# A change to a kernel

A Trainium2 kernel in raw Bass. Each change is traced through the code before it is run; then its result is given, and at the end why.

## The inputs

From the reference program:

~~~python
D_MODEL = 1024
BATCH = 1
SEQ = 512
DEPTH = 2
GRID_W = 64
CTX_LEN = 256
EPS = 1e-6
N_MOD = 6
FNET_GROUPS = 4
FNET_GROUP_DIM = 128
FNET_WIDTH = FNET_GROUPS * FNET_GROUP_DIM
SSD_HEADS = 16
SSD_HEAD_DIM = 64
SSD_INNER = SSD_HEADS * SSD_HEAD_DIM
SSD_GROUPS = 4
SSD_STATE = 128
SSD_CONV = 5
SSD_CHUNK = 128
SSD_CONV_DIM = SSD_INNER + 2 * SSD_GROUPS * SSD_STATE
EVEN_IN = FNET_WIDTH + SSD_INNER + SSD_CONV_DIM + 2 * SSD_HEADS
EVEN_OUT = FNET_WIDTH + SSD_INNER
MLA_HEADS = 16
MLA_NOPE = 64
MLA_ROPE = 32
MLA_QK = MLA_NOPE + MLA_ROPE
MLA_V = 64
MLA_Q_LORA = 384
MLA_KV_LORA = 256
ODD_IN = MLA_Q_LORA + MLA_KV_LORA + MLA_ROPE
ROPE_THETA = 10000.0
Q_BLOCK = 128
PEER_HEADS = 8
PEER_KEYS = 128
PEER_EXPERTS = PEER_KEYS * PEER_KEYS
PEER_QDIM = 256
PEER_TOPK = 16
PEER_TOKEN_BLOCK = 128
kernel_name = "hybrid_fnet_ssd_mla_peer_dit_block"
~~~

The reference program's inputs, by name, type and shape:

~~~text
x: float32 [1, 512, 1024]
c: float32 [1, 1024]
ctx: float32 [1, 256, 1024]
c_ctx: float32 [1024]
l0_w_ada: float32 [1024, 6144]
l0_b_ada: float32 [6144]
l0_norm1: float32 [1024]
l0_w_in: float32 [1024, 3616]
l0_conv_w: float32 [5, 2048]
l0_conv_b: float32 [2048]
l0_dt_bias: float32 [2, 16]
l0_a_log: float32 [2, 16]
l0_d_skip: float32 [2, 16]
l0_ssd_norm: float32 [1024]
l0_w_out: float32 [1536, 1024]
l0_norm2: float32 [1024]
l0_peer_wq: float32 [1024, 2048]
l0_peer_keys: float32 [8, 2, 128, 128]
l0_peer_u: float32 [16384, 1024]
l0_peer_v: float32 [16384, 1024]
l1_w_ada: float32 [1024, 6144]
l1_b_ada: float32 [6144]
l1_norm1: float32 [1024]
l1_w_dqkv: float32 [1024, 672]
l1_q_a_norm: float32 [384]
l1_kv_a_norm: float32 [256]
l1_w_uq: float32 [384, 1536]
l1_w_ukv: float32 [256, 2048]
l1_q_norm: float32 [96]
l1_k_norm: float32 [96]
l1_w_o: float32 [1024, 1024]
l1_norm2: float32 [1024]
l1_peer_wq: float32 [1024, 2048]
l1_peer_keys: float32 [8, 2, 128, 128]
l1_peer_u: float32 [16384, 1024]
l1_peer_v: float32 [16384, 1024]
~~~

## The kernel

This version passes the check below. Parts that the changes do not touch are left out, as marked.

~~~python
from contextlib import ExitStack
import concourse.bass as bass
from concourse import mybir
F32 = mybir.dt.float32
BF16 = mybir.dt.bfloat16
U32 = mybir.dt.uint32
ALU = mybir.AluOpType
ACT = mybir.ActivationFunctionType
AX_X = mybir.AxisListType.X
P = 128
D = 1024
KD = D // P
LAT, CTX = 512, 256
TL, TC = LAT // P, CTX // P
TT = TL + TC
TOK = LAT + CTX
EPS = 1e-6
GROUPS, GDIM = 4, 128
FW = GROUPS * GDIM
HEADS, HD = 16, 64
INNER = HEADS * HD
SG, SN = 4, 128
HG = HEADS // SG
GW = HG * HD
# ... lines 25 to 28 left out
MH, NOPE, ROPE, MV = 16, 64, 32, 64
QK = NOPE + ROPE
QL, KVL = 384, 256
ODD_IN = QL + KVL + ROPE
PH, PK, PQ, TOPK = 8, 128, 256, 16
EXPERTS = PK * PK
LOWEST = -3.0e38
C_ID, C_TRI, C_ONE, C_DFT, C_IOTA = 0, 128, 384, 512, 1024
C_WORDS = 1040
# ... lines 38 to 45 stand in the diff
SLOT = 4096
HO = RO + 3 * SLOT
L0 = HO + KD * TOK
MISC = L0 + 24576
WORDS = 53208
COND_O = MISC + 1536
GP = 4 * 512
def up(sig, n=1):
    sig["total"] += n
    return n
def at(sig, n):
    return sig["base"] + n
def signal(core, name):
    if name not in core["signals"]:
        core["signals"][name] = {"sem": core["ctx"].enter_context(core["nc"].semaphore(name)),
                                 "base": 0, "total": 0}
    return core["signals"][name]
# ... lines 63 to 65 left out
def view(core, start, *shape):
    n = 1
    for s in shape:
        n *= s
    v = core["sb"][:, start:start + n]
    if len(shape) == 2:
        v = v.rearrange("p (a b) -> p a b", b=shape[1])
    if len(shape) == 3:
        v = v.rearrange("p (a b c) -> p a b c", b=shape[1], c=shape[2])
    return v
# ... lines 76 to 79 left out
def ring_plan(core, chunks, slots=3):
    plan = []
# ... lines 82 to 87 left out
def bcast(ap, n):
    return ap.unsqueeze(2).to_broadcast([ap.shape[0], ap.shape[1], n])
# ... lines 90 to 99 left out
SCALES = {0: (1, 0), 2: (4, 1)}
def ada_columns(dve, core, layer, g, bank, done):
# ... lines 102 to 105 left out
                    turned).then_inc(done["sem"], up(done))
    if g in SCALES:
        part, n = SCALES[g]
        c2 = mod[:, part * KD:(part + 1) * KD, :]
        dve.wait_ge(done["sem"], done["total"])
        dve.scalar_tensor_tensor(out=c2, in0=c2, scalar=1.0, in1=bcast(norms[:, n, :], 2),
                                 op0=ALU.add, op1=ALU.mult).then_inc(done["sem"], up(done))
def gate_rows(core, layer, kind, cond):
    return core["gates"][layer, kind, cond:cond + 1, :].to_broadcast([P, D])
def front_stage(core, d):
# ... lines 116 to 118 left out
    bias = view(core, L0 + 8 * GP, 512)
# ... lines 120 to 125 left out
    ss = view(core, MISC, TT)
    rstd = view(core, MISC + 8, TT)
    mod = view(core, S_MOD, 6, 2 * KD)
    shift, scale = (mod[:, n, :].rearrange("p (k c) -> p k c", c=2) for n in range(2))
    w_in = d["l0_w_in"].rearrange("(k p) n -> p k n", p=P)
    cl = signal(core, "condition_loaded")
    const = signal(core, "constants_loaded")
# ... lines 133 to 137 left out
    mm = signal(core, "ada_product_done")
    ro = signal(core, "ada_rows_out")
    tc = signal(core, "ada_rows_turned")
    cm = signal(core, "ada_columns_ready")
    sq = signal(core, "norm_squares_summed")
# ... lines 143 to 147 left out
    with nc.Block() as block:
# ... lines 149 to 155 left out
                             w_in[:, :, W_IN_STARTS[c]:W_IN_STARTS[c] + 512]).then_inc(wf[c]["sem"], up(wf[c], 16))
        @block.gpsimd
        def _(pool):
            pool.memset(view(core, COND_O, KD * 32), 0.0).then_inc(zero["sem"], up(zero))
        @block.scalar
        def _(act):
            act.dma_start(x[:, 0:TL, :], d["x"].rearrange("(t p) n -> p t n", p=P)
                          ).then_inc(xl[0]["sem"], up(xl[0], 16))
            act.dma_start(x[:, TL:TT, :], d["ctx"].rearrange("(t p) n -> p t n", p=P)
                          ).then_inc(xl[1]["sem"], up(xl[1], 16))
# ... lines 166 to 172 stand in the diff
            for t in range(TT):
                if t in (0, TL):
                    act.wait_ge(xl[t // TL]["sem"], at(xl[t // TL], 16))
                if t:
                    act.wait_ge(sq["sem"], sq["total"])
                act.activation(squares, x[:, t, :], ACT.Square,
                               accum_out=ss[:, t:t + 1]).then_inc(sq["sem"], up(sq))
            act.wait_ge(own["sem"], at(own, 1))
            act.activation(rstd, ss, ACT.Sqrt).then_inc(root["sem"], up(root))
            act.wait_ge(cm["sem"], at(cm, 2))
            for t in range(TT):
                c = 0 if t < TL else 1
                act.wait_ge(tr["sem"], at(tr, t + 1))
                for k in range(KD // 2):
                    i = act.activation(ht[:, k, t * P:(t + 1) * P],
                                       pair(core, 2 * (t % 2))[:, k * P:(k + 1) * P], ACT.Identity,
                                       bias=shift[:, k, c:c + 1], scale=scale[:, k, c:c + 1])
                i.then_inc(cola["sem"], up(cola))
# ... lines 191 to 194 left out
                    dve.wait_ge(tr["sem"], at(tr, t - 1))
                dve.tensor_scalar(xn[:, t % 2, :], x[:, t, :], rstd[:, t:t + 1], None,
                                  ALU.mult).then_inc(own["sem"], up(own))
            dve.wait_ge(sq["sem"], at(sq, TT))
            dve.tensor_scalar(ss, ss, 1.0 / D, EPS, ALU.mult, ALU.add).then_inc(own["sem"], up(own))
            dve.wait_ge(root["sem"], at(root, 1))
            dve.reciprocal(rstd, rstd).then_inc(own["sem"], up(own))
            dve.wait_ge(own["sem"], own["total"])
            rows(0)
            rows(1)
            dve.wait_ge(const["sem"], at(const, 64))
            dve.wait_ge(mm["sem"], at(mm, 1))
            dve.tensor_tensor(row, core["ps"][:, 4, :], bias, ALU.add).then_inc(ro["sem"], up(ro))
            dve.wait_ge(tc["sem"], at(tc, 1))
            ada_columns(dve, core, 0, 0, 5, cm)
            dve.wait_ge(cm["sem"], at(cm, 2))
            for t in range(TT):
                c = 0 if t < TL else 1
                dve.wait_ge(tr["sem"], at(tr, t + 1))
# ... lines 214 to 218 left out
                i.then_inc(colv["sem"], up(colv))
# ... lines 220 to 224 left out
                pe.wait_ge(own["sem"], at(own, t + 3))
                if t >= 2:
                    pe.wait_ge(cola["sem"], at(cola, t - 1))
                    pe.wait_ge(colv["sem"], at(colv, t - 1))
# ... lines 229 to 231 left out
                i.then_inc(tr["sem"], up(tr))
            pe.wait_ge(silu["sem"], at(silu, 1))
            for k in range(KD):
                pe.wait_ge(ws[k]["sem"], at(ws[k], 16))
                i = ada_slice(pe, core, slices[k], k, 4)
            i.then_inc(mm["sem"], up(mm))
            pe.wait_ge(const["sem"], at(const, 64))
            turn(0)
            turn(1)
            pe.wait_ge(ro["sem"], at(ro, 1))
            ada_turn(pe, core, row, 5).then_inc(tc["sem"], up(tc))
# ... lines 243 to 246 left out
FT_O = L0
ZS_O = FT_O + GROUPS * TOK
BC_O = ZS_O + TT * INNER
XS_O = BC_O + 2 * SG * TOK
BR_O = XS_O + TT * INNER
# ... lines 252 to 259 left out
def dt_arrays(core):
    return [view(core, DT_O + i * DT_W, TT, 2 * HEADS) for i in range(5)]
def project_stage(core, d):
# ... lines 263 to 265 left out
    zs = view(core, ZS_O, TT, INNER)
    bct = view(core, BC_O, 2 * SG, TOK)
    xs = view(core, XS_O, TT, INNER)
    br = view(core, BR_O, TT, SG * SN)
    cw = view(core, S_CW, 16, TAPS)
    cb = view(core, S_CW + 80, 16)
    rows_in = view(core, S_ROWS, 5, 32)
    DT, EAC, NAC, TOE, CD = dt_arrays(core)
    T0, T1, DTA, ACS = (view(core, MISC + i * DT_W, TT, 2 * HEADS) for i in range(4))
    flat = lambda v: v.rearrange("p a b -> p (a b)")
    tri = view(core, C_TRI, 2, P)
# ... lines 277 to 282 stand in the diff
    acc = [view(core, RO + 2 * SLOT + 2 * SEG, SEG), view(core, RO + 2 * SLOT + 3 * SEG, SEG)]
    sil = [view(core, MISC, TOK), view(core, MISC + TOK, TOK)]
# ... lines 285 to 295 stand in the diff
    ev = signal(core, "project_banks_read")
    cv = signal(core, "conv_step")
# ... lines 298 to 300 left out
    ld = signal(core, "ssd_rows_loaded")
# ... lines 302 to 304 left out
    pr = signal(core, "ssd_prepare_dve")
# ... lines 306 to 309 left out
    NF, NU = GROUPS, UT
    NR = 12
    with nc.Block() as block:
        @block.sync
        def _(sp):
# ... lines 315 to 325 stand in the diff
            sp.wait_ge(so["sem"], at(so, 16))
            sp.dma_start(view(core, SPLIT_O, 2 * TOK)[0:8 * SPLITS, :].bitcast(BF16),
                         d["splits"].rearrange("s (e h) n -> (s e) (h n)", h=HG)
                         ).then_inc(sl["sem"], up(sl, 16))
# ... lines 330 to 332 left out
                pool.memset(pad[b], 0.0).then_inc(zero["sem"], up(zero))
        @block.tensor
        def _(pe):
            def turn(u):
                v = u - NF
                pe.wait_ge(si["sem"], at(si, v + 1))
                if v >= 2:
                    pe.wait_ge(rw["sem"], at(rw, v - 1))
# ... lines 341 to 344 left out
                i.then_inc(tr["sem"], up(tr))
            for u in range(NU):
                s, sig, v = plan[u // 4]
                if u % 4 == 0:
                    pe.wait_ge(sig["sem"], v)
                if u >= 2:
                    pe.wait_ge(ev["sem"], at(ev, u - 1))
                wt = view(core, RO + s * SLOT, KD, 512)
                o = pair(core, 2 * (u % 2))
                for a, b in ((0, LAT), (LAT, TOK)):
                    for k in range(KD):
                        i = pe.matmul(o[:, a:b], wt[:, k, (u % 4) * P:(u % 4 + 1) * P], ht[:, k, a:b],
                                      start=(k == 0), stop=(k == KD - 1))
# ... lines 358 to 371 stand in the diff
            for c in range(6, 8):
                s, sig, v = plan[c]
                pe.wait_ge(sig["sem"], v)
                wt = view(core, RO + s * SLOT, KD, 512)
                for t in range(TT):
                    pe.wait_ge(ev["sem"], at(ev, NU + n - 3 if n >= 4 else NU))
                    for k in range(KD):
                        i = pe.matmul(core["ps"][:, n % 4, :], ht[:, k, t * P:(t + 1) * P],
                                      wt[:, k, :], start=(k == 0), stop=(k == KD - 1))
                    i.then_inc(mm["sem"], up(mm))
                    if n == 1:
                        pe.wait_ge(de["sem"], at(de, 2))
                        pe.wait_ge(pr["sem"], at(pr, 1))
# ... lines 385 to 387 left out
                        i.then_inc(ds["sem"], up(ds))
                    if n == 4:
                        pe.wait_ge(pr["sem"], at(pr, 5))
# ... lines 391 to 393 left out
                                  stop=True).then_inc(sm["sem"], up(sm))
                    if n == 7:
                        pe.wait_ge(pr["sem"], at(pr, 6))
                        for u in range(TT):
                            i = pe.transpose(pair(core, 4)[0:32, u * P:(u + 1) * P], ACS[:, u, :], ident(core))
                        i.then_inc(at_["sem"], up(at_))
# ... lines 400 to 404 left out
                act.wait_ge(cv["sem"], at(cv, TAPS * (v + 1)))
                if v < 8:
                    if v >= 2:
                        act.wait_ge(tr["sem"], at(tr, v - 1))
# ... lines 409 to 413 left out
                               ACT.Silu).then_inc(si["sem"], up(si))
            act.wait_ge(zero["sem"], at(zero, 2))
            for u in range(NU):
                act.wait_ge(mm["sem"], at(mm, u + 1))
                o = pair(core, 2 * (u % 2))
                if u < NF:
                    act.activation(ft[:, u, :], o[:, 0:TOK], ACT.Copy).then_inc(ev["sem"], up(ev))
# ... lines 421 to 423 left out
                    act.wait_ge(cv["sem"], at(cv, TAPS * (v - 1)))
                act.activation(pad[v % 2][:, 2:2 + LAT], o[:, 0:LAT], ACT.Copy)
                act.activation(pad[v % 2][:, CO + 2:CO + 2 + CTX], o[:, LAT:TOK],
                               ACT.Copy).then_inc(ev["sem"], up(ev))
# ... lines 428 to 431 left out
                act.wait_ge(mm["sem"], at(mm, NU + b + 1))
                act.activation(part[:, n0:n1], core["ps"][:, 4 + b, 0:n1 - n0], ACT.Copy).then_inc(de["sem"], up(de))
            act.wait_ge(ld["sem"], at(ld, 16))
            act.activation(rows_in[:, 3, :], rows_in[:, 1, :], ACT.Exp).then_inc(ex["sem"], up(ex))
            for n in range(2 * TT):
                act.wait_ge(mm["sem"], at(mm, NU + n + 3))
                c, t = divmod(n, TT)
                act.activation(zs[:, t, c * 512:(c + 1) * 512], core["ps"][:, n % 4, :],
                               ACT.Silu).then_inc(ev["sem"], up(ev))
                if n == 1:
                    act.wait_ge(pr["sem"], at(pr, 3))
                    act.activation(flat(T1), flat(T1), ACT.Exp).then_inc(ex["sem"], up(ex))
                    act.wait_ge(ex["sem"], ex["total"])
                    act.activation(flat(T1), flat(T1), ACT.Ln, bias=1.0).then_inc(ex["sem"], up(ex))
                if n == 4:
                    act.wait_ge(pr["sem"], at(pr, 9))
                    act.activation(flat(EAC), flat(ACS), ACT.Exp).then_inc(ex["sem"], up(ex))
                    act.activation(flat(TOE), flat(TOE), ACT.Exp).then_inc(ex["sem"], up(ex))
                    act.activation(flat(CD), flat(CD), ACT.Exp).then_inc(ex["sem"], up(ex))
        @block.vector
        def _(dve):
            W = SEG - 4
            def rows(v):
                dve.wait_ge(tr["sem"], at(tr, v + 1))
                o = (xs[:, :, v * P:(v + 1) * P] if v < 8 else br[:, :, (v - 8) * P:(v - 7) * P])
                dve.tensor_copy(o, pair(core, 4 + 2 * (v % 2))[:, 0:TOK].rearrange(
                    "p (t n) -> p t n", n=P)).then_inc(rw["sem"], up(rw))
            dve.wait_ge(taps_in["sem"], at(taps_in, 16))
            for v in range(NU - NF):
                dve.wait_ge(ev["sem"], at(ev, NF + v + 1))
                if v >= 2:
                    dve.wait_ge(si["sem"], at(si, v - 1))
                a = acc[v % 2]
                dve.tensor_scalar(a[:, 0:W], pad[v % 2][:, 0:W], cw[:, v, 0:1], cb[:, v:v + 1],
                                  ALU.mult, ALU.add).then_inc(cv["sem"], up(cv))
                for j in range(1, TAPS):
                    dve.wait_ge(cv["sem"], cv["total"])
                    dve.scalar_tensor_tensor(out=a[:, 0:W], in0=pad[v % 2][:, j:j + W],
                                             scalar=cw[:, v, j:j + 1], in1=a[:, 0:W],
                                             op0=ALU.mult, op1=ALU.add).then_inc(cv["sem"], up(cv))
# ... lines 472 to 474 left out
                              ALU.add).then_inc(pr["sem"], up(pr))
            dve.wait_ge(ld["sem"], at(ld, 16))
            dve.wait_ge(ds["sem"], at(ds, 1))
            dve.wait_ge(tr["sem"], at(tr, NR))
            dve.tensor_tensor(T0, core["ps"][:, 6, 0:DT_W].rearrange("p (a b) -> p a b", b=32),
                              rows_in[:, 0:1, :].to_broadcast([P, TT, 32]), ALU.add).then_inc(pr["sem"], up(pr))
            dve.wait_ge(pr["sem"], pr["total"])
            dve.scalar_tensor_tensor(out=flat(T1), in0=flat(T0), scalar=-1.0, in1=flat(T0),
                                     op0=ALU.mult, op1=ALU.min).then_inc(pr["sem"], up(pr))
            dve.wait_ge(ex["sem"], at(ex, 3))
            dve.scalar_tensor_tensor(out=flat(DT), in0=flat(T0), scalar=0.0, in1=flat(T1),
                                     op0=ALU.max, op1=ALU.add).then_inc(pr["sem"], up(pr))
            dve.wait_ge(pr["sem"], pr["total"])
            dve.scalar_tensor_tensor(out=DTA, in0=DT, scalar=-1.0,
                                     in1=rows_in[:, 3:4, :].to_broadcast([P, TT, 32]),
                                     op0=ALU.mult, op1=ALU.mult).then_inc(pr["sem"], up(pr))
            dve.wait_ge(sm["sem"], at(sm, 1))
            for r in range(2):
                i = dve.tensor_copy(ACS[:, :, r * HEADS:(r + 1) * HEADS],
                                    core["ps"][:, 7, r * DT_W:(r + 1) * DT_W].rearrange("p (a b) -> p a b", b=32)
                                    [:, :, r * HEADS:(r + 1) * HEADS])
            i.then_inc(pr["sem"], up(pr))
            dve.tensor_copy(flat(CD), core["ps"][:, 6, DT_W:2 * DT_W]).then_inc(pr["sem"], up(pr))
            dve.wait_ge(pr["sem"], pr["total"])
            dve.tensor_tensor(flat(TOE), flat(CD), flat(ACS), ALU.subtract).then_inc(pr["sem"], up(pr))
            dve.tensor_scalar(flat(NAC), flat(ACS), -1.0, None, ALU.mult).then_inc(pr["sem"], up(pr))
            dve.tensor_tensor(rows_in[:, 4, 0:16], rows_in[:, 2, 0:16], rows_in[:, 2, 16:32],
                              ALU.add).then_inc(pr["sem"], up(pr))
            dve.wait_ge(at_["sem"], at(at_, 1))
            dve.wait_ge(si["sem"], at(si, NU - NF))
            sums = pair(core, 4)[0:32, 0:TOK]
            dve.tensor_copy(halves[0:32, 0, :], sums).then_inc(pr["sem"], up(pr))
            dve.wait_ge(pr["sem"], pr["total"])
            dve.tensor_tensor(left[0:32], sums, halves[0:32, 0, :], ALU.subtract).then_inc(pr["sem"], up(pr))
            dve.wait_ge(pr["sem"], pr["total"])
            dve.tensor_copy(halves[0:32, 1, :], left[0:32]).then_inc(pr["sem"], up(pr))
            dve.wait_ge(pr["sem"], pr["total"])
            dve.tensor_tensor(halves[0:32, 2, :], left[0:32], halves[0:32, 1, :],
                              ALU.subtract).then_inc(pr["sem"], up(pr))
    close(core)
def fourier_stage(core, d):
# ... lines 516 to 522 left out
    mm = signal(core, "dft_channels_done")
# ... lines 524 to 528 left out
    xs = view(core, XS_O, TT, INNER)
    skip = view(core, S_ROWS, 5, 32)[:, 4, 0:HEADS]
    N = TT * 2
    with nc.Block() as block:
# ... lines 533 to 537 left out
        def _(pe):
# ... lines 539 to 548 left out
            for n in range(2 * GROUPS):
                g = n // 2
                tiles, first, tb, L = ((TL, 0, cl, LAT), (TC, TL, cc, CTX))[n % 2]
# ... lines 552 to 561 left out
        def _(dve):
# ... lines 563 to 566 left out
            for t in range(TT):
                dve.tensor_tensor(y[:, t, :].rearrange("p (h c) -> p h c", c=HD),
                                  xs[:, t, :].rearrange("p (h c) -> p h c", c=HD),
                                  bcast(skip, HD), ALU.mult).then_inc(sk["sem"], up(sk))
# ... lines 571 to 575 left out
def ssd_stage(core, d):
    nc = core["nc"]
    y = view(core, HO, TT, INNER)
# ... lines 579 to 614 stand in the diff
    atr = signal(core, "ada_rows_turned")
    ao = signal(core, "ada_columns_ready")
    cols = [0]
    for _l, g in groups:
        cols.append(cols[-1] + (2 if g in SCALES else 1))
    st = signal(core, "gates_stored")
    with nc.Block() as block:
        def store_gates(sp, q):
            layer, g = groups[q]
# ... lines 624 to 626 left out
            for j in (0, 1) if g == 1 else (2, 3):
                sp.dma_start(core["gates"][layer, g - 1, :, (j % 2) * 512:(j % 2 + 1) * 512],
# ... lines 629 to 634 stand in the diff
                    if q * KD + k >= 2:
                        sp.wait_ge(am["sem"], at(am, q * KD + k - 1))
                    sp.dma_start(ada_w[s], d[f"l{layer}_w_ada"][k * P:(k + 1) * P, g * GP:(g + 1) * GP]
                                 ).then_inc(sig["sem"], up(sig, 16))
# ... lines 639 to 650 stand in the diff
                act.wait_ge(fr["sem"], at(fr, n + 1))
                if n >= 2:
                    act.wait_ge(mo["sem"], at(mo, n - 1))
                for h in range(HG):
                    c = r * HEADS + g * HG + h
# ... lines 656 to 709 stand in the diff
                if n >= 2:
                    pool.wait_ge(bk["sem"], at(bk, n - 1))
                pool.tensor_tensor(per(XD[:, n % 2, :]), per(xs[:, t, g * GW:(g + 1) * GW]),
                                   bcast(DT[:, t, c:c + HG], HD), ALU.mult).then_inc(xo["sem"], up(xo))
                pool.wait_ge(xo["sem"], xo["total"])
                pool.tensor_tensor(per(XE[:, n % 2, :]), per(XD[:, n % 2, :]),
                                   bcast(TOE[:, t, c:c + HG], HD), ALU.mult).then_inc(xo["sem"], up(xo))
        @block.tensor
        def _(pe):
            pe.wait_ge(sl["sem"], sl["base"])
            def front(n):
                r, t, g = steps[n]
                if n >= 2:
                    pe.wait_ge(eo["sem"], at(eo, n - 1))
# ... lines 724 to 759 stand in the diff
                    if k == 0 and q:
                        pe.wait_ge(ao["sem"], at(ao, cols[q]))
                    pe.wait_ge(sig["sem"], v)
                    ada_slice(pe, core, ada_w[s], k, 7).then_inc(am["sem"], up(am))
                if q < len(groups) and k == KD:
# ... lines 765 to 774 stand in the diff
def gate_stage(core, d):
    nc = core["nc"]
# ... lines 777 to 783 stand in the diff
    ld = signal(core, "ssd_gain_loaded")
    ow = [signal(core, f"out_weights{n}_loaded") for n in range(4)]
    gt = signal(core, "gate_rows_step")
    qs = signal(core, "gate_squares_summed")
    tr = signal(core, "gate_rows_turned")
    ca = signal(core, "gate_low_columns_out")
    cv = signal(core, "gate_high_columns_out")
# ... lines 791 to 808 stand in the diff
                    dve.tensor_tensor(yt, yt, bcast(rstd[:, t * SG:(t + 1) * SG], GW),
                                      ALU.mult).then_inc(gt["sem"], up(gt))
                if t >= 1:
                    u = t - 1
                    dve.wait_ge(tr["sem"], at(tr, u + 1))
                    for k in range(KD // 2, KD):
                        i = dve.tensor_scalar(ms[:, k, u * P:(u + 1) * P],
                                              pair(core, 2 * (u % 2))[:, k * P:(k + 1) * P],
                                              gain[:, k:k + 1], None, ALU.mult)
# ... lines 818 to 834 stand in the diff
                    i = act.activation(ms[:, k, t * P:(t + 1) * P],
                                       pair(core, 2 * (t % 2))[:, k * P:(k + 1) * P], ACT.Copy,
                                       scale=gain[:, k:k + 1])
                i.then_inc(ca["sem"], up(ca))
# ... lines 839 to 845 stand in the diff
                for k in range(KD):
# ... lines 847 to 857 left out
S_SS = S_BASE + 200
S_UP = C_TRI
S_RS = S_BASE + 216
S_PEER = S_BASE + 488
# ... lines 862 to 865 left out
def mla_up_stage(core, d):
    nc = core["nc"]
    NH = MH // 2
# ... lines 869 to 877 left out
    sq = view(core, MISC, 2, NH * QK)
    ss = view(core, S_SS, 3, NH)
    rs = view(core, S_SS + 3 * NH, 3, NH)
    gain = view(core, S_UP, 2, QK)
# ... lines 882 to 888 left out
    ld = signal(core, "up_weights_loaded")
    mm = signal(core, "up_product_done")
# ... lines 891 to 899 left out
    items = []
# ... lines 901 to 1020 left out
def attention_stage(core, d):
# ... lines 1022 to 1026 left out
    pr = [view(core, MISC + 512, TOK), view(core, C_TRI, TOK)]
# ... lines 1028 to 1031 left out
    sc = signal(core, "scores_ready")
# ... lines 1033 to 1041 left out
    scale = QK ** -0.5
    ow = [signal(core, f"out_weights{n}_loaded") for n in range(4)]
    def place(n):
        m, a, j = n // 4, n // 2 % 2, n % 2
        return 2 * (m // 2) + a, 2 * (m % 2) + j
# ... lines 1047 to 1053 stand in the diff
                h, q = place(n)
                if n >= 2:
# ... lines 1056 to 1060 left out
                i.then_inc(sc["sem"], up(sc))
# ... lines 1062 to 1113 left out
        def _(act):
            for n in range(N + 2):
# ... lines 1116 to 1124 left out
                if n < N:
# ... lines 1126 to 1128 left out
                    act.activation(pr[n % 2], pair(core, 2 * (n % 2))[:, 0:TOK], ACT.Exp,
                                   bias=nm[:, n:n + 1], scale=scale,
# ... lines 1131 to 1133 left out
BATCH = 4
NB = TOPK // BATCH
SIDE = PQ // 2
RING = 32
# ... lines 1138 to 1150 left out
QS = 64
# ... lines 1152 to 1154 left out
def peer_block(core, d, layer, lhs, K):
# ... lines 1156 to 1309 left out
    with nc.Block() as block:
# ... lines 1311 to 1656 left out
        def _(dve):
# ... lines 1658 to 1827 left out
            for g in range(POS):
# ... lines 1829 to 1833 left out
                if half_at(g):
                    c, part = half_at(g)
# ... lines 1836 to 1848 left out
def program(nc, d, stages):
    with ExitStack() as ctx:
        core = {"nc": nc, "ctx": ctx, "signals": {}, "gates": d["gates"],
                "sb": ctx.enter_context(nc.sbuf_tensor("arena", [P, WORDS], F32)),
                "ps": ctx.enter_context(nc.psum_tensor("banks", [P, 8, 512], F32))}
# ... lines 1854 to 1873 left out
def shape_constants():
    import numpy as np
    const = np.zeros((P, C_WORDS), np.float32)
    const[:, C_ID:C_ID + P] = np.eye(P)
    k, l = np.meshgrid(np.arange(P), np.arange(P), indexing="ij")
# ... lines 1879 to 1886 stand in the diff
        return np.concatenate([np.cos(a), sign * np.sin(a)], 1) / np.sqrt(n)
    const[:, C_DFT:C_DFT + 2 * P] = dft(GDIM, 1.0)
    const[:, C_IOTA:C_IOTA + TOPK] = np.arange(TOPK)
    rows, cols = np.repeat(np.arange(LAT // 64), 64), np.arange(LAT) % 64
    inv = (np.float32(10000.0) ** (-np.arange(0, 16, 2, dtype=np.float32) / np.float32(16))).astype(np.float32)
    ang = np.concatenate([rows[:, None].astype(np.float32) * inv, cols[:, None].astype(np.float32) * inv], 1)
    rope = np.stack([np.cos(ang), np.sin(ang)], 0).astype(np.float32)
    rope = rope.reshape(2, TL, P, 16).transpose(2, 0, 1, 3).reshape(P, 2 * TL * 16)
    const[:, C_ID2:C_ID2 + 64] = np.tile(np.eye(64), (2, 1))
    return {"const": const, "const_bf": const_bf, "dft_lat": dft(LAT, -1.0).astype(np.float32),
            "dft_ctx": dft(CTX, -1.0).astype(np.float32), "rope": np.ascontiguousarray(rope)}
def kernel(**inputs):
# ... lines 1899 to 1914 left out
    ada_rows = np.zeros((6, 4, 32, 512), np.float32)
# ... lines 1916 to 1940 left out
~~~

## The check

Each version is built for the chip and then run in the instruction-level simulator with its race detector on. The run must end, and the outputs must be finite and agree with the reference within bounds. A version can fail by a data race, a semaphore race, a deadlock, NaN or inf, wrong values, a read of memory that it has not written, or a refusal by the build. The simulator fills memory that was never written with NaN and refuses most reads of bytes that still belong to an earlier tile.

## Change 1, to the kernel above

~~~diff
--- before.py
+++ after.py
@@ -38,8 +38,7 @@
 S_COND = 1040
 S_MOD = 1056
 S_NORM = S_MOD + 2 * 96
-S_BF = S_NORM + 32
-S_SEL = S_BF + 192
+S_SEL = S_NORM + 32
 S_BASE = S_SEL + 4
 XO = 2048
 RO = XO + TT * D
@@ -166,7 +165,7 @@
             act.dma_start(view(core, 0, C_WORDS), d["const"]).then_inc(const["sem"], up(const, 16))
             act.dma_start(view(core, S_NORM, 4 * KD), d["norms"]).then_inc(const["sem"], up(const, 16))
             act.dma_start(bias, d["ada_rows"][0]).then_inc(const["sem"], up(const, 16))
-            act.dma_start(view(core, S_BF, 196), d["const_bf"]).then_inc(const["sem"], up(const, 16))
+            act.dma_start(view(core, S_SEL, 4), d["const_bf"]).then_inc(const["sem"], up(const, 16))
             act.wait_ge(cl["sem"], at(cl, 16))
             act.wait_ge(zero["sem"], at(zero, 1))
             act.activation(cond32[:, :, 0:2], cond, ACT.Silu).then_inc(silu["sem"], up(silu))
@@ -277,6 +276,7 @@
     ones = view(core, C_ONE, P)
     part = view(core, ZS_O + 5 * INNER, TOK)
     fold = view(core, ZS_O + 5 * INNER + TOK, 32)
+    wdt = view(core, ZS_O + 4 * INNER, KD, 2 * HEADS)
     halves = view(core, RO + 2 * SLOT, SPLITS * TOK // 2).bitcast(BF16).rearrange("p (s n) -> p s n", n=TOK)
     left = view(core, RO + 2 * SLOT + SPLITS * TOK // 2, TOK)
     pad = [view(core, RO + 2 * SLOT, SEG), view(core, RO + 2 * SLOT + SEG, SEG)]
@@ -285,11 +285,12 @@
     w = d["l0_w_in"].rearrange("(k p) n -> p k n", p=P)
     UT = (FW + CONV) // P
     starts = W_IN_STARTS
-    widths = [512] * 5 + [2 * HEADS] + [512] * 2
     ring = [signal(core, f"ring_slot{s}_loaded") for s in range(2)]
     first = [signal(core, f"w_in_first{c}_loaded") for c in range(2)]
-    plan = [(c % 2, first[c], first[c]["base"]) if c < 2 else (c % 2, ring[c % 2], at(ring[c % 2], 16 * (c // 2)))
-            for c in range(8)]
+    use = {2: (0, 1), 3: (1, 1), 4: (0, 2), 6: (1, 2), 7: (0, 3)}
+    plan = {c: (c, first[c], first[c]["base"]) for c in range(2)}
+    plan.update({c: (s, ring[s], at(ring[s], 16 * n)) for c, (s, n) in use.items()})
+    dl = signal(core, "dt_weights_loaded")
     taps_in = signal(core, "conv_taps_loaded")
     zero = signal(core, "conv_pads_zeroed")
     mm = signal(core, "project_product_done")
@@ -315,11 +316,12 @@
             sp.dma_start(view(core, S_CW, 96), d["conv"]).then_inc(taps_in["sem"], up(taps_in, 16))
             sp.dma_start(flat(rows_in[:, 0:3, :]), d["ssd_rows"].to_broadcast([P, 96])
                          ).then_inc(ld["sem"], up(ld, 16))
-            for c, (s, sig, _v) in enumerate(plan[2:], 2):
-                q = c - 2
-                sp.wait_ge(mm["sem"], at(mm, 4 * (q + 1) if q < 5 else NU + 2))
-                sp.dma_start(view(core, RO + s * SLOT, KD, 512)[:, :, 0:widths[c]],
-                             w[:, :, starts[c]:starts[c] + widths[c]]).then_inc(sig["sem"], up(sig, 16))
+            sp.dma_start(wdt, w[:, :, starts[5]:starts[5] + 2 * HEADS]).then_inc(dl["sem"], up(dl, 16))
+            for c in use:
+                s, sig, _v = plan[c]
+                sp.wait_ge(mm["sem"], at(mm, 4 * (c - 1 if c < 5 else c - 2)))
+                sp.dma_start(view(core, RO + s * SLOT, KD, 512),
+                             w[:, :, starts[c]:starts[c] + 512]).then_inc(sig["sem"], up(sig, 16))
             sp.wait_ge(pr["sem"], at(pr, 14))
             sp.wait_ge(ex["sem"], at(ex, 6))
             sp.dma_start(d["splits"].rearrange("s c n -> c s n"), halves[0:32]).then_inc(so["sem"], up(so, 16))
@@ -358,14 +360,12 @@
                 i.then_inc(mm["sem"], up(mm))
                 if NF <= u - 2 < NF + NR:
                     turn(u - 2)
-            s, sig, v = plan[5]
-            pe.wait_ge(sig["sem"], v)
+            pe.wait_ge(dl["sem"], at(dl, 16))
             pe.wait_ge(rw["sem"], at(rw, NR))
-            wt = view(core, RO + s * SLOT, KD, 512)
             for b, (n0, n1) in enumerate(((0, LAT), (LAT, TOK))):
                 for k in range(KD):
                     j = k % 4
-                    i = pe.matmul(core["ps"][32 * j:32 * j + 32, 4 + b, 0:n1 - n0], wt[:, k, 0:2 * HEADS],
+                    i = pe.matmul(core["ps"][32 * j:32 * j + 32, 4 + b, 0:n1 - n0], wdt[:, k, :],
                                   ht[:, k, n0:n1], start=(k < 4), stop=(k >= 4))
                 i.then_inc(mm["sem"], up(mm))
             n = 0
@@ -579,36 +579,47 @@
     bct = view(core, BC_O, 2 * SG, TOK)
     xs = view(core, XS_O, TT, INNER)
     br = view(core, BR_O, TT, SG * SN)
-    E = view(core, RO + 4096, 2, 512)
-    M = view(core, RO + 5120, 2, 512)
-    XD = view(core, RO + 6144, 2, GW)
-    XE = view(core, RO + 6656, 2, GW)
-    TMP = view(core, RO + 7168, GW)
-    HS = view(core, RO + 7424, 2, INNER)
+    HS = [view(core, RO + 4096, INNER), view(core, RO + 9728, INNER)]
+    E = view(core, RO + 6656, 2, 512)
+    M = view(core, RO + 7680, 2, 512)
+    XD = view(core, RO + 8704, 2, GW)
+    XE = view(core, RO + 9216, 2, GW)
+    CM = view(core, RO + 10752, 2, P)
+    zs = view(core, ZS_O, TT, INNER)
+    tri = view(core, C_TRI, 2, P)
+    sq = xs[:, TT - 1, :]
+    ss = view(core, S_BASE, TT * SG)
     DT, EAC, NAC, TOE, CD = dt_arrays(core)
-    flat = lambda v: v.rearrange("p a b -> p (a b)")
     sums = view(core, SPLIT_O, 2 * TOK).bitcast(BF16).rearrange("p (h n) -> p h n", n=TOK)
     pick = view(core, S_SEL, 4).bitcast(BF16)
-    neg = view(core, S_BF + 64, P).bitcast(BF16).rearrange("p (r l) -> p r l", l=P)
-    ident_bf = view(core, S_BF, 64).bitcast(BF16)
     sl = signal(core, "ssd_splits_loaded")
-    hz = signal(core, "ssd_states_zeroed")
     fr = signal(core, "ssd_scores_done")
     eo = signal(core, "ssd_decay_ready")
+    cm = signal(core, "ssd_scores_masked")
     mo = signal(core, "ssd_masked_ready")
     xo = signal(core, "ssd_inputs_ready")
     bk = signal(core, "ssd_products_done")
     ac = signal(core, "ssd_added")
+    gt = signal(core, "gate_rows_step")
+    qs = signal(core, "gate_squares_summed")
+    ld = signal(core, "ssd_gain_loaded")
+    ow = [signal(core, f"out_weights{n}_loaded") for n in range(4)]
     order = [[4, 5, 0, 1, 2, 3], [5, 4, 3, 2, 1, 0]]
     steps = [(r, t, g) for r in range(2) for t in order[r] for g in range(SG)]
     NS = len(steps)
     assert NS == 6 * KD
+    opening = [t == order[r][0] for r, t, _g in steps]
+    closing = [t == order[r][-1] for r, t, _g in steps]
+    AC = [0]
+    for n in range(NS):
+        AC.append(AC[n] + (2 if opening[n] or closing[n] else 3))
+    gated_at = {n: steps[n][1] for n in range(SG * TT + SG - 1, NS - 1, SG)}
     groups = [(0, 1), (0, 2), (1, 0), (1, 1), (1, 2)]
     assert len(groups) * (KD + 1) <= NS
     plan = ring_plan(core, len(groups) * KD, 2)
     ada_w = [view(core, RO + s * GP, GP) for s in range(2)]
-    ada_row = view(core, RO + 9472, 512)
-    ada_bias = view(core, RO + 9984, 2, 512)
+    ada_row = view(core, RO + 5120, 512)
+    ada_bias = [view(core, RO + 5632, 512), view(core, RO + 6144, 512)]
     bl = [signal(core, f"ada_bias{s}_loaded") for s in range(2)]
     am = signal(core, "ada_product_done")
     ar = signal(core, "ada_rows_out")
@@ -629,6 +640,7 @@
                              ada_row[32 * j:32 * j + 2, :]).then_inc(st["sem"], up(st, 16))
         @block.sync
         def _(sp):
+            sp.dma_start(view(core, S_BASE + 64, KD), d["ssd_norm"]).then_inc(ld["sem"], up(ld, 16))
             for q, (layer, g) in enumerate(groups):
                 for k in range(KD):
                     s, sig, _v = plan[q * KD + k]
@@ -639,12 +651,14 @@
                     if k == 0:
                         if q >= 2:
                             sp.wait_ge(ar["sem"], at(ar, q - 1))
-                        sp.dma_start(ada_bias[:, q % 2, :], d["ada_rows"][3 * layer + g]
+                        sp.dma_start(ada_bias[q % 2], d["ada_rows"][3 * layer + g]
                                      ).then_inc(bl[q % 2]["sem"], up(bl[q % 2], 16))
                     if k == 1 and q >= 1:
                         store_gates(sp, q - 1)
             store_gates(sp, len(groups) - 1)
             sp.wait_ge(st["sem"], at(st, 16 * 4 * 2))
+            sp.wait_ge(ao["sem"], at(ao, cols[-1]))
+            load_out_weights(sp, core, d["l0_w_out"], RO, ow, 0)
         @block.scalar
         def _(act):
             for n, (r, t, g) in enumerate(steps):
@@ -656,54 +670,83 @@
                     i = act.activation(E[:, n % 2, h * P:(h + 1) * P], core["ps"][:, n % 2, h * P:(h + 1) * P],
                                        ACT.Exp, bias=NAC[:, t, c:c + 1])
                 i.then_inc(eo["sem"], up(eo))
+                if n - 2 in gated_at:
+                    u = gated_at[n - 2]
+                    act.wait_ge(gt["sem"], at(gt, 2 * (TT - u)))
+                    if u < TT - 1:
+                        act.wait_ge(qs["sem"], qs["total"])
+                    for j in range(SG):
+                        i = act.activation(sq[:, j * GW:(j + 1) * GW], y[:, u, j * GW:(j + 1) * GW], ACT.Square,
+                                           accum_out=ss[:, u * SG + j:u * SG + j + 1])
+                    i.then_inc(qs["sem"], up(qs))
         @block.vector
         def _(dve):
             def mask(n):
-                dve.wait_ge(eo["sem"], at(eo, n + 1))
+                r = steps[n][0]
                 dve.wait_ge(fr["sem"], at(fr, n + 1))
                 if n >= 2:
+                    dve.wait_ge(mo["sem"], at(mo, n - 1))
+                dve.tensor_tensor(CM[:, n % 2, :], core["ps"][:, 2 + n % 2, 0:P], tri[:, r, :],
+                                  ALU.mult).then_inc(cm["sem"], up(cm))
+                dve.wait_ge(eo["sem"], at(eo, n + 1))
+                dve.wait_ge(cm["sem"], at(cm, n + 1))
+                if n >= 2:
                     dve.wait_ge(bk["sem"], at(bk, n - 1))
-                sc = core["ps"][:, 2 + n % 2, 0:P].unsqueeze(1).to_broadcast([P, HG, P])
-                dve.tensor_tensor(M[:, n % 2, :].rearrange("p (h l) -> p h l", l=P),
-                                  E[:, n % 2, :].rearrange("p (h l) -> p h l", l=P), sc,
-                                  ALU.mult).then_inc(mo["sem"], up(mo))
+                dve.scalar_tensor_tensor(out=M[:, n % 2, :].rearrange("p (h l) -> p h l", l=P),
+                                         in0=E[:, n % 2, :].rearrange("p (h l) -> p h l", l=P), scalar=1.0,
+                                         in1=CM[:, n % 2:n % 2 + 1, :].to_broadcast([P, HG, P]),
+                                         op0=ALU.min, op1=ALU.mult).then_inc(mo["sem"], up(mo))
             def add(n):
                 r, t, g = steps[n]
                 c = r * HEADS + g * HG
                 yg = y[:, t, g * GW:(g + 1) * GW]
-                hs = HS[:, r, g * GW:(g + 1) * GW]
-                per = lambda v: v.rearrange("p (h c) -> p h c", c=HD)
+                hs = HS[r][:, g * GW:(g + 1) * GW]
+                part = lambda v, h: v[:, h * HD:(h + 1) * HD]
                 dve.wait_ge(bk["sem"], at(bk, n + 1))
                 if n:
-                    dve.wait_ge(ac["sem"], ac["total"])
-                dve.tensor_tensor(per(TMP), per(core["ps"][:, 4 + n % 2, GW:2 * GW]),
-                                  bcast(EAC[:, t, c:c + HG], HD), ALU.mult).then_inc(ac["sem"], up(ac))
+                    dve.wait_ge(ac["sem"], at(ac, AC[n]))
+                if not opening[n]:
+                    for h in range(HG):
+                        i = dve.scalar_tensor_tensor(
+                            out=part(yg, h), in0=part(core["ps"][:, 4 + n % 2, GW:2 * GW], h),
+                            scalar=EAC[:, t, c + h:c + h + 1], in1=part(yg, h), op0=ALU.mult, op1=ALU.add)
+                    i.then_inc(ac["sem"], up(ac))
+                if opening[n]:
+                    dve.tensor_copy(hs, core["ps"][:, 6, 0:GW]).then_inc(ac["sem"], up(ac))
+                elif not closing[n]:
+                    for h in range(HG):
+                        i = dve.scalar_tensor_tensor(
+                            out=part(hs, h), in0=part(hs, h), scalar=CD[:, t, c + h:c + h + 1],
+                            in1=part(core["ps"][:, 6, 0:GW], h), op0=ALU.mult, op1=ALU.add)
+                    i.then_inc(ac["sem"], up(ac))
+                if not opening[n]:
+                    dve.wait_ge(ac["sem"], at(ac, AC[n] + 1))
                 dve.tensor_tensor(yg, yg, core["ps"][:, 4 + n % 2, 0:GW], ALU.add).then_inc(ac["sem"], up(ac))
-                dve.tensor_tensor(per(hs), per(hs), bcast(CD[:, t, c:c + HG], HD),
-                                  ALU.mult).then_inc(ac["sem"], up(ac))
+            def gate(u, j):
+                o = y[:, u, j * 2 * GW:(j + 1) * 2 * GW]
                 dve.wait_ge(ac["sem"], ac["total"])
-                dve.tensor_tensor(yg, yg, TMP, ALU.add).then_inc(ac["sem"], up(ac))
-                dve.tensor_tensor(hs, hs, core["ps"][:, 6, 0:GW], ALU.add).then_inc(ac["sem"], up(ac))
-            dve.wait_ge(hz["sem"], at(hz, 1))
+                dve.tensor_tensor(o, o, zs[:, u, j * 2 * GW:(j + 1) * 2 * GW], ALU.mult).then_inc(gt["sem"], up(gt))
             mask(0)
             for n in range(NS):
                 if n + 1 < NS:
                     mask(n + 1)
                 add(n)
+                for j in range(2):
+                    if n - j in gated_at:
+                        gate(gated_at[n - j], j)
                 q, k = divmod(n, KD + 1)
                 if q < len(groups) and k == KD - 1:
                     dve.wait_ge(bl[q % 2]["sem"], at(bl[q % 2], 16 * (q // 2 + 1)))
                     dve.wait_ge(am["sem"], at(am, (q + 1) * KD))
                     if q:
                         dve.wait_ge(st["sem"], at(st, 32 * sum(g > 0 for _l, g in groups[:q])))
-                    dve.tensor_tensor(ada_row, core["ps"][:, 7, :], ada_bias[:, q % 2, :],
+                    dve.tensor_tensor(ada_row, core["ps"][:, 7, :], ada_bias[q % 2],
                                       ALU.add).then_inc(ar["sem"], up(ar))
                 if q < len(groups) and k == KD:
                     dve.wait_ge(atr["sem"], at(atr, q + 1))
                     ada_columns(dve, core, *groups[q], 7, ao)
         @block.gpsimd
         def _(pool):
-            pool.memset(flat(HS), 0.0).then_inc(hz["sem"], up(hz))
             for n, (r, t, g) in enumerate(steps):
                 c = r * HEADS + g * HG
                 per = lambda v: v.rearrange("p (h c) -> p h c", c=HD)
@@ -724,36 +767,31 @@
                     pe.wait_ge(mo["sem"], at(mo, n - 1))
                 pe.matmul(core["ps"][:, 2 + n % 2, 0:P], bct[:, g, t * P:(t + 1) * P],
                           bct[:, SG + g, t * P:(t + 1) * P], start=True, stop=True)
-                pe.matmul(core["ps"][:, n % 2, :].rearrange("p (h l) -> p h l", l=P), ident_bf,
-                          neg[:, r:r + 1, :].to_broadcast([P, HG, P]), start=True, stop=False)
                 e = r * SG + g
                 pe.matmul(core["ps"][:, n % 2, :].rearrange("p (h l) -> p h l", l=P),
                           pick[0:8 * SPLITS, e:e + 1].to_broadcast([8 * SPLITS, P]),
                           sums[0:8 * SPLITS, :, t * P:(t + 1) * P],
-                          start=False, stop=True).then_inc(fr["sem"], up(fr))
+                          start=True, stop=True).then_inc(fr["sem"], up(fr))
             front(0)
             for n, (r, t, g) in enumerate(steps):
                 if n + 1 < NS:
                     front(n + 1)
                 pe.wait_ge(mo["sem"], at(mo, n + 1))
                 pe.wait_ge(xo["sem"], at(xo, 2 * n + 2))
-                if n >= 4:
-                    pe.wait_ge(ac["sem"], at(ac, 5 * (n - 3)))
-                else:
-                    pe.wait_ge(hz["sem"], at(hz, 1))
-                    if n >= 2:
-                        pe.wait_ge(ac["sem"], at(ac, 5 * (n - 1)))
-                if n >= 4:
-                    pe.wait_ge(ac["sem"], at(ac, 5 * (n - 1)))
+                if n >= 2:
+                    pe.wait_ge(ac["sem"], at(ac, AC[n - 1]))
                 for h in range(HG):
-                    pe.matmul(core["ps"][:, 4 + n % 2, h * HD:(h + 1) * HD], M[:, n % 2, h * P:(h + 1) * P],
-                              XD[:, n % 2, h * HD:(h + 1) * HD], start=True, stop=True)
-                pe.matmul(core["ps"][:, 4 + n % 2, GW:2 * GW], bct[:, SG + g, t * P:(t + 1) * P],
-                          HS[:, r, g * GW:(g + 1) * GW], start=True, stop=True)
-                if n:
-                    pe.wait_ge(ac["sem"], at(ac, 5 * n))
-                pe.matmul(core["ps"][:, 6, 0:GW], br[:, t, g * SN:(g + 1) * SN], XE[:, n % 2, :],
-                          start=True, stop=True).then_inc(bk["sem"], up(bk))
+                    i = pe.matmul(core["ps"][:, 4 + n % 2, h * HD:(h + 1) * HD], M[:, n % 2, h * P:(h + 1) * P],
+                                  XD[:, n % 2, h * HD:(h + 1) * HD], start=True, stop=True)
+                if not opening[n]:
+                    i = pe.matmul(core["ps"][:, 4 + n % 2, GW:2 * GW], bct[:, SG + g, t * P:(t + 1) * P],
+                                  HS[r][:, g * GW:(g + 1) * GW], start=True, stop=True)
+                if not closing[n]:
+                    if n:
+                        pe.wait_ge(ac["sem"], at(ac, AC[n]))
+                    i = pe.matmul(core["ps"][:, 6, 0:GW], br[:, t, g * SN:(g + 1) * SN], XE[:, n % 2, :],
+                                  start=True, stop=True)
+                i.then_inc(bk["sem"], up(bk))
                 q, k = divmod(n, KD + 1)
                 if q < len(groups) and k < KD:
                     s, sig, v = plan[q * KD + k]
@@ -765,10 +803,10 @@
                     pe.wait_ge(ar["sem"], at(ar, q + 1))
                     ada_turn(pe, core, ada_row, 7).then_inc(atr["sem"], up(atr))
     close(core)
-def load_out_weights(sp, core, weights, base, ow):
+def load_out_weights(sp, core, weights, base, ow, *columns):
     K = weights.shape[0] // P
     w = weights.rearrange("(k p) n -> p k n", p=P)
-    for c in range(2):
+    for c in columns:
         for part, (a, b) in enumerate(((0, K // 2), (K // 2, K))):
             sp.dma_start(view(core, base + c * K * 512, K, 512)[:, a:b, :], w[:, a:b, c * 512:(c + 1) * 512]
                          ).then_inc(ow[2 * c + part]["sem"], up(ow[2 * c + part], 16))
@@ -777,7 +815,7 @@
     y = view(core, HO, TT, INNER)
     zs = view(core, ZS_O, TT, INNER)
     ms = view(core, BC_O, KD, TOK)
-    sq = view(core, XS_O, INNER)
+    sq = view(core, XS_O + (TT - 1) * INNER, INNER)
     ss = view(core, S_BASE, TT * SG)
     rstd = view(core, S_BASE + 32, TT * SG)
     gain = view(core, S_BASE + 64, KD)
@@ -791,18 +829,22 @@
     with nc.Block() as block:
         @block.sync
         def _(sp):
-            sp.dma_start(gain, d["ssd_norm"]).then_inc(ld["sem"], up(ld, 16))
-            load_out_weights(sp, core, d["l0_w_out"], RO, ow)
+            load_out_weights(sp, core, d["l0_w_out"], RO, ow, 1)
         @block.vector
         def _(dve):
-            for t in range(TT):
-                dve.tensor_tensor(y[:, t, :], y[:, t, :], zs[:, t, :], ALU.mult).then_inc(gt["sem"], up(gt))
-            dve.wait_ge(qs["sem"], at(qs, TT))
-            dve.tensor_scalar(ss, ss, 1.0 / GW, EPS, ALU.mult, ALU.add).then_inc(gt["sem"], up(gt))
-            dve.wait_ge(qs["sem"], at(qs, TT + 1))
-            dve.reciprocal(rstd, rstd).then_inc(gt["sem"], up(gt))
+            def level(v):
+                dve.tensor_scalar(v, v, 1.0 / GW, EPS, ALU.mult, ALU.add).then_inc(gt["sem"], up(gt))
+            dve.wait_ge(qs["sem"], qs["base"])
+            level(ss[:, SG:])
+            dve.tensor_tensor(y[:, 0, :], y[:, 0, :], zs[:, 0, :], ALU.mult).then_inc(gt["sem"], up(gt))
+            dve.wait_ge(qs["sem"], at(qs, 1))
+            dve.reciprocal(rstd[:, SG:], rstd[:, SG:]).then_inc(gt["sem"], up(gt))
+            dve.wait_ge(qs["sem"], at(qs, 2))
+            level(ss[:, 0:SG])
+            dve.wait_ge(qs["sem"], at(qs, 3))
+            dve.reciprocal(rstd[:, 0:SG], rstd[:, 0:SG]).then_inc(gt["sem"], up(gt))
             dve.wait_ge(gt["sem"], gt["total"])
-            dve.wait_ge(ld["sem"], at(ld, 16))
+            dve.wait_ge(ld["sem"], ld["base"])
             for t in range(TT + 1):
                 if t < TT:
                     yt = y[:, t, :].rearrange("p (g c) -> p g c", c=GW)
@@ -818,17 +860,16 @@
                     i.then_inc(cv["sem"], up(cv))
         @block.scalar
         def _(act):
-            for t in range(TT):
-                act.wait_ge(gt["sem"], at(gt, t + 1))
-                if t:
-                    act.wait_ge(qs["sem"], qs["total"])
-                for g in range(SG):
-                    i = act.activation(sq[:, g * GW:(g + 1) * GW], y[:, t, g * GW:(g + 1) * GW], ACT.Square,
-                                       accum_out=ss[:, t * SG + g:t * SG + g + 1])
-                i.then_inc(qs["sem"], up(qs))
-            act.wait_ge(gt["sem"], at(gt, TT + 1))
-            act.activation(rstd, ss, ACT.Sqrt).then_inc(qs["sem"], up(qs))
-            act.wait_ge(ld["sem"], at(ld, 16))
+            act.wait_ge(gt["sem"], at(gt, 1))
+            act.activation(rstd[:, SG:], ss[:, SG:], ACT.Sqrt).then_inc(qs["sem"], up(qs))
+            act.wait_ge(gt["sem"], at(gt, 2))
+            for g in range(SG):
+                i = act.activation(sq[:, g * GW:(g + 1) * GW], y[:, 0, g * GW:(g + 1) * GW], ACT.Square,
+                                   accum_out=ss[:, g:g + 1])
+            i.then_inc(qs["sem"], up(qs))
+            act.wait_ge(gt["sem"], at(gt, 4))
+            act.activation(rstd[:, 0:SG], ss[:, 0:SG], ACT.Sqrt).then_inc(qs["sem"], up(qs))
+            act.wait_ge(ld["sem"], ld["base"])
             for t in range(TT):
                 act.wait_ge(tr["sem"], at(tr, t + 1))
                 for k in range(KD // 2):
@@ -839,7 +880,7 @@
         @block.tensor
         def _(pe):
             for t in range(TT):
-                pe.wait_ge(gt["sem"], at(gt, TT + 3 + t))
+                pe.wait_ge(gt["sem"], at(gt, 6 + t))
                 if t >= 2:
                     pe.wait_ge(ca["sem"], at(ca, t - 1))
                     pe.wait_ge(cv["sem"], at(cv, t - 1))
@@ -1047,7 +1088,7 @@
     with nc.Block() as block:
         @block.sync
         def _(sp):
-            load_out_weights(sp, core, d["l1_w_o"], RO + SLOT, ow)
+            load_out_weights(sp, core, d["l1_w_o"], RO + SLOT, ow, 0, 1)
         @block.tensor
         def _(pe):
             def score(n):
@@ -1879,8 +1920,7 @@
     const[:, C_TRI:C_TRI + P] = k <= l
     const[:, C_TRI + P:C_TRI + 2 * P] = k >= l
     pick = np.arange(P)[:, None] % 8 == np.arange(8)[None, :]
-    const_bf = np.concatenate([np.eye(P), np.where(k > l, -1e30, 0), np.where(k < l, -1e30, 0), pick], 1)
-    const_bf = (const_bf.astype(np.float32).view(np.uint32) >> 16).astype(np.uint16).view(np.float32)
+    const_bf = (pick.astype(np.float32).view(np.uint32) >> 16).astype(np.uint16).view(np.float32)
     const[:, C_ONE:C_ONE + P] = 1
     def dft(n, sign):
         a = 2 * np.pi * ((np.arange(n)[:, None] * np.arange(n)[None, :]) % n) / n
~~~

### Trace

1. Hunks in order.
   - `S_BF` goes; `S_SEL = S_NORM + 32` and `S_BASE` drop by 192 words.
   - The `const_bf` load shrinks to 4 words at `S_SEL`.
   - Project stage: `wdt` at `ZS_O + 4 * INNER`, a `use` table, signal `dl`, and new sync waits.
   - The PE's dt product reads `wdt`.
   - Ssd setup: new offsets in `RO`, plus `CM`, `tri`, `sq`, `ss`, `AC`, `opening`, `closing`, `gated_at`.
   - Sync: gain load and half of the output weights move in.
   - ACT: squares inside the ssd loop.
   - DVE: `mask` and `add` rewritten, `gate` added.
   - Pool: the memset of `HS` goes.
   - PE: the bf16 mask matmul goes, conditional matmuls, `AC` waits.
   - `load_out_weights` takes `*columns`.
   - Gate stage: product and square for tile 0 only, level and root for tiles 1 to 5 and then for tile 0, new `gt`/`qs` counts.
   - Attention passes `0, 1`.
   - Host: `const_bf` is `pick` alone.

2. Constants. `S_NORM` = 1056 + 192 = 1248, `S_SEL` = 1280, `S_BASE` = 1284. `norms` takes 4 * 8 = 32 words and ends at 1280. `pick` is 8 two-byte values, 4 float words, matching `view(core, S_SEL, 4)`. Four increments of 16 on `const` remain, so the waits for 64 hold. Everything based on `S_BASE` moves down together, away from `XO` = 2048.

3. Project ring. Slot uses are c=0 slot 0, c=1 slot 1, c=2 slot 0 (16), c=3 slot 1 (16), c=4 slot 0 (32), c=6 slot 1 (32), c=7 slot 0 (48). Sync waits `4 * (c - 1 if c < 5 else c - 2)`: c=2 waits 4 (chunk 0 done), c=3 waits 8, c=4 waits 12 (chunk 2, slot 0), c=6 waits 16 (chunk 3, slot 1), c=7 waits 20 (chunk 4, slot 0). Each load follows the last read of its slot. Can two DMAs on one ring semaphore mix? The c=4 load waits for `mm` 12, which the PE reaches only after `ring[0]` is at 16. The c=7 load likewise follows 32. No mixing.

4. `wdt`: 256 words at `ZS_O + 4096`. `part` starts at `ZS_O + 5120`, so they are disjoint. It overlaps `zs[:, 4, 0:256]`, which ACT writes at n=4 after `mm` NU+7; the dt product increments `mm` to NU+2 first on the same in-order PE. The DMA starts in a new block, after the front stage's block. The PE waits `dl` at 16. The partition sets `32*j` are unchanged.

5. Layout of `RO` in ssd: `ada_w` 0–4096, `HS[0]` 4096–5120, `ada_row` 5120–5632, biases 5632–6144 and 6144–6656, `E` to 7680, `M` to 8704, `XD` to 9216, `XE` to 9728, `HS[1]` to 10752, `CM` to 11008. The old buffers also reached 11008 (9984 + 1024), so the high end is unchanged and nothing overlaps. `DT_O` and `SPLIT_O` are defined in lines left out.

6. Masking. Formerly -1e30 entered the exponent. Now `E` may hold huge values or inf where s > l. Does that reach an output? `op0=ALU.min` with 1.0 brings inf to 1, and `op1=ALU.mult` uses `CM`, which is 0 there by `tri`. Hence 1 * 0 = 0, not inf * 0. For kept entries the exponent is at most 0 up to rounding, so the clamp keeps them. Direction 0 kept k <= l before, and `tri[:, 0]` is k <= l; direction 1 is k >= l. Whether any monitor objects to an intermediate inf is not shown; the stated check names finite outputs.

7. `CM` and the PSUM banks. `mask(n)` waits `fr` n+1 and `mo` n-1, so `mask(n-2)` has finished reading `CM[n % 2]`. The write is followed by the wait `cm` n+1 before the second instruction reads it. `front(n)` rewrites bank `2 + n % 2` only after `mo` n-1, which follows the read into `CM`. The `M` slot is guarded by `bk` n-1. The new STT has in0 and in1 in SBUF, both starting at partition 0. In `front`, dropping the mask matmul makes the sums matmul first in its group, and it now has `start=True`.

8. `AC` values. Opening steps are n=0..3 and 24..27; closing are 20..23 and 44..47. `add` increments: opening gives copy and y add, 2; closing gives y STT and y add, 2; middle gives y STT, hs STT, y add, 3. This matches `AC`. The wait `AC[n] + 1` is met by the y STT; the hs increment follows it on the same queue, strict FIFO by the Trainium skill's tensor engine page. The last of four STTs carries the increment and the others precede it.

9. PE reads. At n=4 the cross matmul reads `HS[0]` for g=0, written by add(0). The wait `AC[3]` covers steps 0..2. At n=28 `AC[27]` covers add(24), which wrote `HS[1]`. Bank `4 + n % 2` was last read by add(n-2), covered. Bank 6 is rewritten after `AC[n]`, covering add(n-1). Is a skipped matmul's region read? At opening, DVE reads only columns 0:GW and bank 6; at closing, bank 6 is not read. Without a memset, `HS` is first written by the opening copy, before any read. The initial state being zero makes the copy and the omitted cross term exact. DVE's hs write at n waits `bk` n+1, after the PE's read. Each STT in `add` has one PSUM tensor input, and the PSUM page allows at most one.

10. In-loop gating. `gated_at` keys are 27, 31, 35, 39, 43, with u = 5, 4, 3, 2, 1. `y[:, 5]` receives its last direction-1 add at n=27. Gate halves run at n=27 and 28 after waiting `ac` total. ACT waits `gt` 2 at n=29, 4 at n=33, up to 10 at n=45. Does ACT at n=29 block DVE? gate(5, 1) follows mask(29), needing `eo` 30, which ACT issues before its `gt` wait. add(28) needs PE step 28, whose `front(29)` needs only `eo` 28. No cycle; n=45 repeats this shape with E(45) issued first.

11. `sq` is `xs[:, 5, :]`. Pool last reads tile 5 at n=27. ACT's write follows `gt` 2, which follows add(28), `bk` 29 and the PE's wait on `xo` through 58. Ordered. Later squares wait `qs` total. `ss` at `S_BASE` (24 words) and the gain at +64 do not overlap. The locations of `S_CW` and `S_ROWS` are left out, but their shown readers are in earlier blocks.

12. Early output weights: K = 1536/128 = 12, column 0 fills `RO`..6144, over `ada_w`, `HS[0]`, `ada_row` and bias 0. Sync waits `st` 128 (four gate groups, two stores each) and `ao` 8 (1+2+2+1+2), reached at n=44. `HS[0]` was last read at n=23, bias 0 at n=43, `ada_row` by the turn before `ao`. Bias 1 begins at 6144. Column 1 fills 6144..12288 in the next block. The consumers of `ow` are left out; each semaphore still receives one increment of 16.

13. Gate stage. DVE: level (`gt` 1), tile 0 product (2). ACT: sqrt after 1 (`qs` 1), squares after 2 (`qs` 2). DVE: reciprocal (3), level (4). ACT: sqrt after 4 (`qs` 3). DVE: reciprocal (5), then tiles 6..11. PE waits `6 + t`, and t=0 gives 6. `qs` base is 5 squares from ssd, and those cover `ss[:, SG:]`. No cycle.

14. Weighing. No fault was found. The riskiest new access is the reading of unmasked `E`, closed by `op0=ALU.min, op1=ALU.mult` with the zeroed `CM`; next is the weight load over `HS[0]`, closed by `sp.wait_ge(ao["sem"], at(ao, cols[-1]))`. What remains is a possible objection to an intermediate inf and the lines left out. The forecast is a pass.

Verdict before the run: it passes the check (chance of passing: 84 in 100).

### Result

The version produced NaN or inf.

~~~text
NonfiniteError: dt.float32@banks_set+256:[[4096, 128], [1, 128]]_acted has 1724 nonfinite elements, 10.5224609375%
~~~

## Trying a fix

The message names the output of an ACT activation over `banks`, element 256, 128 columns: bank 0, third head of an even step, so the `ACT.Exp` in `ssd_stage`. Of 128 * 128 elements, 1724 are nonfinite. Without the -1e30 matmul, that bank plus bias `NAC` holds positive differences on the discarded side of `tri`. `Exp` overflows there, and the check stops on its output before `op0=ALU.min` can clamp it. The removal of the `neg` matmul set it off. Step 6 saw the inf but counted it harmless. A repair has to bound the exponent before `Exp`. Clamping it at 0 on DVE, in the same bank, changes no kept value beyond rounding, keeps the new masking by `CM` and needs no constant back.

~~~diff
--- before.py
+++ after.py
@@ -663,11 +663,10 @@
         def _(act):
             for n, (r, t, g) in enumerate(steps):
-                act.wait_ge(fr["sem"], at(fr, n + 1))
+                act.wait_ge(cm["sem"], at(cm, n + 1))
                 if n >= 2:
                     act.wait_ge(mo["sem"], at(mo, n - 1))
                 for h in range(HG):
-                    c = r * HEADS + g * HG + h
                     i = act.activation(E[:, n % 2, h * P:(h + 1) * P], core["ps"][:, n % 2, h * P:(h + 1) * P],
-                                       ACT.Exp, bias=NAC[:, t, c:c + 1])
+                                       ACT.Exp)
                 i.then_inc(eo["sem"], up(eo))
                 if n - 2 in gated_at:
@@ -683,6 +682,10 @@
         def _(dve):
             def mask(n):
-                r = steps[n][0]
+                r, t, g = steps[n]
+                c = r * HEADS + g * HG
                 dve.wait_ge(fr["sem"], at(fr, n + 1))
+                for h in range(HG):
+                    e = core["ps"][:, n % 2, h * P:(h + 1) * P]
+                    dve.tensor_scalar(e, e, NAC[:, t, c + h:c + h + 1], 0.0, ALU.add, ALU.min)
                 if n >= 2:
                     dve.wait_ge(mo["sem"], at(mo, n - 1))
~~~

Every exponent is now at most 0, so `Exp` stays at or below 1. The `CM` product follows the four clamps on DVE and its `cm` increment covers them; ACT waits for it, and `front` reuses the bank only after `eo`. No count changes. ACT's wait depends only on `front(n)` and earlier DVE work, so no cycle appears. Left are the mixed pointer and immediate scalars, and a later fault that the overflow hid. Chance of passing: 85 in 100.

The patched version passed the check.

The pass confirms that bounding the exponent before `ACT.Exp` is enough; the patched version was not run on a chip. The offset in the message does not by itself single out that `Exp`: the `Identity` in `front_stage` and the `Copy` in `gate_stage` read the same slice at `k` = 2 of an even tile. The pass points to the `Exp`, because the patch changes only its argument and the order around it. It cures the fault, since no overflow is formed, and `CM` still does the masking. `ALU.min` with 1.0 in `mask` now has nothing left to clamp beyond the small error of the exp itself, which near an argument of 0 may put a result slightly above 1 on a chip. Given up is an overlap: ACT's exp of step n+1 now waits for `cm`, so it can no longer run beside DVE's `add(n-1)`.

## Why change 1 failed

The check lists "NaN or inf" among its failures without limiting it to outputs, so it applies to an ACT result on the way. Before the change the -1e30 term entered the sum ahead of the exp, and the exp gave 0 on the excluded side. Without it the argument there is a positive difference, because `DTA` carries `scalar=-1.0` and the sums fall along the scan. Above about 88.7 an fp32 exp is inf, and `op0=ALU.min` stands after it.

A chip would likely be unharmed: if DVE's `min` takes inf to 1, the zero in `CM` makes the product 0.

The trace in hindsight. Step 6 went wrong, and step 14 repeated it. Step 6 found that "`E` may hold huge values or inf where s > l", then asked only "Does that reach an output?" It closed with "Whether any monitor objects to an intermediate inf is not shown; the stated check names finite outputs." That reading was too narrow, because the check also lists "NaN or inf" as a failure by itself. Nothing printed bounds the exp's argument on the excluded side, so the printed lines pointed to a possible overflow; its size depends on inputs not printed. Step 6 also named only s > l, which is direction 0; in direction 1 the side is s < l.

A smaller slip is in step 10: `front(29)` does not need "only `eo` 28". It also waits `mo` at 28, which mask(27) supplies, so the no-cycle conclusion stands.

To carry over. When a mask moves from before an exp to after it, bound the exp's argument over the excluded elements too. Under this check an inf in an intermediate fails even if a later clamp and a zero factor would remove it.
